# A change to a kernel

A Trainium2 kernel in raw Bass. Each change is traced through the code before it is run; then its result is given, and at the end why.

## The inputs

From the reference program:

~~~python
D_MODEL = 1024
BATCH = 1
SEQ = 512
DEPTH = 2
CHUNK = 64
Q_BLOCK = 128
D_RNN = 1024
N_RNN_BLOCKS = 8
RNN_BLOCK = D_RNN // N_RNN_BLOCKS
CONV_WIDTH = 4
LRU_C = 8.0
N_HEADS = 16
HEAD_DIM = 64
D_ATTN = N_HEADS * HEAD_DIM
D_FF = 2816
EPS = 1e-6
N_BRANCH = 2
OFF_LRU_X = 0
OFF_LRU_G = OFF_LRU_X + D_RNN
OFF_Q = OFF_LRU_G + D_RNN
OFF_K = OFF_Q + D_ATTN
OFF_V = OFF_K + D_ATTN
OFF_F = OFF_V + D_ATTN
OFF_GATE = OFF_F + N_HEADS
D_IN = OFF_GATE + N_BRANCH * D_MODEL
DEPTH_2 = 1
MEM_LEN = 256
NEG_INF = -1e30
CONV_WIDTH_2 = 512
CONV_KERNEL = 31
NSA_HEADS = 8
NSA_WIDTH = NSA_HEADS * HEAD_DIM
NSA_KV_GROUPS = 2
HEADS_PER_GROUP = NSA_HEADS // NSA_KV_GROUPS
KV_WIDTH = NSA_KV_GROUPS * HEAD_DIM
MIX_WIDTH = CONV_WIDTH_2 + NSA_WIDTH
ROT_DIM = HEAD_DIM // 4
ROPE_THETA = 500000.0
CMP_BLOCK = 32
CMP_STRIDE = 16
CMP_HIDDEN = 128
SEL_BLOCK = 64
N_SELECT = 16
N_LOCAL_SEL = 2
FORCED_SCORE = 1e9
WINDOW = 512
WIN_Q_BLOCK = 128
SEL_Q_CHUNK = 32
MEM_HEADS = 4
def setup_inputs(seed=0):
    out = dict(first_inputs(seed))
    for name, value in second_inputs(seed + 1).items():
        if name != "x":
            out[name + "_2"] = value
    return out
def setup_inputs(seed=0):
    import zlib
    import numpy as np
    out = dict(_drawn_inputs(seed))
    spreads = {}
    factors = {'g_ffn1': 4.264,
     'g_mix': 4.881,
     'b_gate': 8.0,
     'b_a': 8.0,
     'b_x': 8.0,
     'g_q': 8.0,
     'g_k': 8.0,
     'g_ffn2': 5.128,
     'mix_norm_g_2': 7.314,
     'conv_dw_b_2': 4.234,
     'conv_ln_g_2': 7.425,
     'conv_ln_b_2': 8.0,
     'cmp_pos_2': 8.0,
     'cmp_b1_2': 8.0,
     'cmp_b2_2': 8.0,
     'mem_q_norm_g_2': 8.0,
     'mem_kv_norm_g_2': 8.0,
     'peer_norm_g_2': 8.0,
     'peer_w_q_2': 4.932,
     'peer_sub_keys_2': 4.938,
     'peer_u_2': 5.479,
     'peer_v_2': 4.963,
     'final_norm_g_2': 2.819}
    for name, (base, spread) in spreads.items():
        noise = np.random.default_rng([zlib.crc32(name.encode()), seed]).standard_normal(out[name].shape)
        drawn = base * np.exp(spread * noise) if base else spread * noise
        out[name] = __import__('jax').numpy.asarray(drawn.astype(out[name].dtype))
    for name, factor in factors.items():
        out[name] = (out[name] * factor).astype(out[name].dtype)
    return out
~~~

## The kernel

This version passes the check below. Parts that the changes do not touch are left out, as marked.

~~~python
import numpy as np
import concourse.bass as bass
from concourse import mybir
from contextlib import ExitStack
F32 = mybir.dt.float32
F32R = mybir.dt.float32r
U32 = mybir.dt.uint32
I32 = mybir.dt.int32
ACT = mybir.ActivationFunctionType
ALU = mybir.AluOpType
AX = mybir.AxisListType
P = 128
D = 1024
S = 512
DC = D // P
# ... lines 16 to 18 left out
HEADS = 16
# ... lines 20 to 24 left out
PRM = {}
for _n, _w in (("g_ffn1", 8), ("g_mix", 8), ("g_ffn2", 8), ("b_gate", 16), ("conv_w", 32), ("conv_b", 8),
               ("b_a", 8), ("b_x", 8), ("lam", 8), ("b_f", 1), ("g_q", 1), ("g_k", 1)):
    PRM[_n] = (sum(w for _, w in PRM.values()), _w)
NPRM = sum(w for _, w in PRM.values())
LAYER_TILES = (("up", 22), ("down", 11), ("v", 1), ("lx", 4), ("lg", 1), ("wax", 1), ("lg", 3), ("lru", 8), ("f", 1),
               ("v", 3), ("qk", 8), ("attn", 8), ("wo", 4), ("up", 22), ("down", 11))
# ... lines 32 to 39 stand in the diff
        self.t, self.n, self.ph = 0, 0, 0
    def enter_layer(self, layer):
        self.base_q, self.base_n, self.base_ph = layer * (TL // 2), layer * PN_LAYER, layer * PHASES_LAYER
        self.t, self.n, self.ph = 0, 0, 0
    def leave_layers(self):
        assert (self.t, self.n, self.ph) == (TL, PN_LAYER, PHASES_LAYER), (self.t, self.n, self.ph)
        self.enter_layer(LAYERS)
class Tile:
    def __init__(self, cur, i, j, pairs):
        self.i, self.j = i, j
        self.k = i * 2 + j
        self.p = (cur.t + j) % 2
        self.t = cur.base_q * 2 + i * 2 + (cur.t + j)
        self.loads = cur.base_q + i + (cur.t + j) // 2
        self.next_p = 1 - self.p
        self.next_loads = cur.base_q + i + (cur.t + j + 1) // 2
        self.n = cur.base_n + i * (2 * pairs) + (cur.n + pairs * j)
        self.b = 2 * ((cur.n + pairs * j) % 2)
def one_tile(cur):
    tile = Tile(cur, 0, 0, 1)
    cur.t += 1
    cur.n += 1
    return tile
def tiles(eng, cur, count, pairs=1):
    half = count // 2
    if half > 1:
        with eng.Fori(0, half) as i:
            for j in (0, 1):
                yield Tile(cur, i, j, pairs)
    elif half:
        for j in (0, 1):
            yield Tile(cur, 0, j, pairs)
    if count % 2:
        yield Tile(cur, 0, count - 1, pairs)
    cur.t += count
    cur.n += count * pairs
# ... lines 76 to 80 left out
    def sem(self, name):
        if name not in self.sems:
            self.sems[name] = self.stack.enter_context(self.nc.semaphore(name))
        return self.sems[name]
def phase_end(c, eng, cur):
    eng.drain().then_inc(c.sem("phase_done"), 1)
    cur.ph += 1
    eng.wait_ge(c.sem("phase_done"), cur.base_ph * 3 + 3 * cur.ph)
    carry_wait(c, eng)
def carry_wait(c, eng):
    eng.sem_inc(c.sem("wait_carried"), 1)
def sp_weight_loads(c, sp, stream, first, count, between):
# ... lines 93 to 96 left out
    half = count // 2
# ... lines 98 to 109 left out
def act_split(c, act, t, p, loads):
    act.wait_ge(c.sem(f"w_loaded{p}"), loads * 16 + 16)
    act.wait_ge(c.sem("tile_done"), t + 1)
    for half in range(2):
        cols = slice(half * TILE // 2, (half + 1) * TILE // 2)
        c.nc.scalar.activation(c.WH[p][:, cols], c.RAW[p][:, cols], ACT.Copy).then_inc(c.sem("w_hi"), 1)
def dve_split(c, dve, t, p):
    for half in range(2):
# ... lines 118 to 121 left out
def act_next(c, act, tile):
    act_split(c, act, tile.t + 1, tile.next_p, tile.next_loads)
def dve_next(c, dve, tile):
    dve_split(c, dve, tile.t + 1, tile.next_p)
def pe_half(c, pe, t, half):
    pe.wait_ge(c.sem("w_split"), t * 2 + (half + 1))
def mm3(c, out, wh, wl, xh, xl, start, stop):
    c.nc.tensor.matmul(out, wh, xh, start=start, stop=False)
    c.nc.tensor.matmul(out, wh, xl, start=False, stop=False)
    return c.nc.tensor.matmul(out, wl, xh, start=False, stop=stop)
def pe_pair_tile(c, pe, tile, XH, XL, width=S):
    pe_half(c, pe, tile.t, 0)
    pe.wait_ge(c.sem("ps_done"), tile.n + 1)
    WH = c.WH[tile.p][:, :].rearrange("p (k m c) -> p k m c", k=DC, m=2)
    WL = c.WL[tile.p][:, :].rearrange("p (k m c) -> p k m c", k=DC, m=2)
    for k in range(DC):
        if k == DC // 2:
            pe_half(c, pe, tile.t, 1)
        for m in range(2):
            last = mm3(c, c.PB[:, tile.b + m, :width], WH[:, k, m, :], WL[:, k, m, :],
                       XH[:, k, :width], XL[:, k, :width], k == 0, k == DC - 1)
    last.then_inc(c.sem("tile_done"), 1)
# ... lines 144 to 148 left out
def act_raw(c, act, v, N, X, g, XH, chunks=range(DC), width=S, fresh=True):
# ... lines 150 to 154 left out
def dve_raw(c, dve, v, X, g, XH, XL, chunks=range(DC), width=S):
# ... lines 156 to 159 left out
            .then_inc(c.sem("xn_lo"), 1)
# ... lines 161 to 164 left out
        last = c.nc.gpsimd.tensor_tensor(N.SQ[:, 0, :width], N.SQ[:, 0, :width], N.SQ[:, k, :width], ALU.add)
# ... lines 166 to 168 left out
def pe_sum(c, pe, v, N, width=S, tokens=False):
    pe.wait_ge(c.sem("sq_sum"), v + 1)
    if tokens:
        for tb in range(width // P):
            c.nc.tensor.matmul(c.PB[:, 5, tb:tb + 1], N.SQ[:, 0, tb * P:tb * P + P], c.ONES[:, 0:1],
                               start=True, stop=True)
    c.nc.tensor.matmul(c.PB[:, 4, :width], c.ONES[:, :], N.SQ[:, 0, :width], start=True, stop=True)\
        .then_inc(c.sem("norm_sum"), 1)
# ... lines 177 to 190 left out
def act_chase(c, act, w, N, free, between=None):
    for k in range(DC):
        act.wait_ge(c.sem("nx_ready"), w * DC + (k + 1))
        free(k)
        c.nc.scalar.activation(c.XH[:, k, :], N.SQ[:, k, :], ACT.Copy).then_inc(c.sem("nx_hi"), 1)
        if k == 3 and between:
            between()
def dve_chase(c, dve, w, N, g, between=None):
    V = c.nc.vector
    def low(k):
        dve.wait_ge(c.sem("nx_hi"), w * DC + (k + 1))
        V.tensor_tensor(c.XL[:, k, :], N.SQ[:, k, :], c.XH[:, k, :].bitcast(F32), ALU.subtract)\
            .then_inc(c.sem("nx_lo"), 1)
    for k in range(DC):
        V.scalar_tensor_tensor(out=N.SQ[:, k, :], in0=c.X[:, k, :], scalar=g(k), in1=N.RB[:, :],
                               op0=ALU.mult, op1=ALU.mult).then_inc(c.sem("nx_ready"), 1)
# ... lines 207 to 212 left out
def pe_first_tile(c, pe, tile, lo, base, XH, XL, width=S, middle=None):
    pe_half(c, pe, tile.t, 0)
    pe.wait_ge(c.sem("ps_done"), tile.n + 1)
    WH = c.WH[tile.p][:, :].rearrange("p (k m c) -> p k m c", k=DC, m=2)
    WL = c.WL[tile.p][:, :].rearrange("p (k m c) -> p k m c", k=DC, m=2)
    for k in range(DC):
        pe.wait_ge(c.sem(lo), base + (k + 1))
        if k == DC // 2:
            pe_half(c, pe, tile.t, 1)
        for m in range(2):
            last = mm3(c, c.PB[:, tile.b + m, :width], WH[:, k, m, :], WL[:, k, m, :],
                       XH[:, k, :width], XL[:, k, :width], k == 0, k == DC - 1)
        if k == DC - 1:
            last.then_inc(c.sem("tile_done"), 1)
        if k == 2 and middle:
            middle()
def pe_raw_tokens(c, pe, cur, v, w, N):
    tile = one_tile(cur)
    pe_half(c, pe, tile.t, 0)
    pe.wait_ge(c.sem("ps_done"), tile.n + 1)
    pe.wait_ge(c.sem("x_new"), x_stage(v) * DC + DC)
    WH = c.WH[tile.p][:, :].rearrange("p (k c) -> p k c", k=DC)
    WL = c.WL[tile.p][:, :].rearrange("p (k c) -> p k c", k=DC)
    for k in range(DC):
        pe.wait_ge(c.sem("xn_lo"), v * DC + (k + 1))
# ... lines 238 to 243 left out
        last.then_inc(c.sem("chunk_used" if k < DC - 1 else "tile_done"), 1)
        if k == 2:
            pe_sum(c, pe, v, N, tokens=True)
def act_raw_tokens(c, act, tile, u, OUT):
    act.wait_ge(c.sem("tile_done"), tile.t + 3)
    act.wait_ge(c.sem("tok_ready"), u + 1)
    for tb, bank in enumerate((tile.b, tile.b + 1, 6, 7)):
        last = c.nc.scalar.activation(OUT[:, tb, :], c.PB[:, bank, :256], ACT.Copy, scale=c.RT[:, tb:tb + 1])
    last.then_inc(c.sem("ps_done"), 1)
def act_mix_head(c, act, cur, v, w, N, OUT):
# ... lines 254 to 256 left out
    def free(k):
        if k < DC - 1:
            act.wait_ge(c.sem("chunk_used"), w * (DC - 1) + (k + 1))
        else:
            act.wait_ge(c.sem("tile_done"), tile.t + 3)
# ... lines 262 to 267 left out
def up_tiles(eng, cur):
    yield one_tile(cur)
    for tile in tiles(eng, cur, FC - 1):
        tile.k = tile.k + 1
        yield tile
# ... lines 273 to 279 stand in the diff
    late = 2 * ((cur.n - 1) % 2)
    early = 2 - late
    for tile, k0 in down_tiles(pe, cur):
        WH = c.WH[tile.p][:, :].rearrange("p (k m c) -> p k m c", k=2, m=DC)
        WL = c.WL[tile.p][:, :].rearrange("p (k m c) -> p k m c", k=2, m=DC)
        pe.wait_ge(c.sem("h_lo"), f * FC + (tile.k * 2 + 2))
        def part(m, kk):
# ... lines 287 to 289 left out
        if k0 == FC // 2 - 1:
            pe_half(c, pe, tile.t, 1)
            for m in range(DC):
                part(m, 0)
                part(m, 1).then_inc(c.sem("x_part" if m < DC - 1 else "tile_done"), 1)
# ... lines 295 to 302 left out
                        pe.wait_ge(c.sem("ps_done"), end + 1)
# ... lines 304 to 306 left out
                        pe.wait_ge(c.sem("ps_done"), end + 2)
# ... lines 308 to 310 left out
        last.then_inc(c.sem("tile_done"), 1)
# ... lines 312 to 325 left out
def act_ffn(c, act, cur, f, v, first_down=None):
    N = c.NORM_FFN
    for tile in up_tiles(act, cur):
# ... lines 329 to 335 left out
        c.nc.scalar.activation(c.HH[:, tile.k, :], c.PROD[:, s, :], ACT.Copy).then_inc(c.sem("h_hi"), 1)
# ... lines 337 to 340 left out
def dve_ffn(c, dve, cur, f, v, first_down=None, low=None):
    V = c.nc.vector
    N = c.NORM_FFN
    for tile in up_tiles(dve, cur):
# ... lines 345 to 348 left out
        dve.wait_ge(c.sem("tile_done"), tile.t + 3)
        V.tensor_tensor(c.PB[:, 6 + s, :], c.PB[:, tile.b, :], N.RB[:, :], ALU.mult).then_inc(c.sem("up_scaled"), 1)
        V.tensor_tensor(c.PROD[:, s, :], c.PB[:, tile.b + 1, :], N.RB[:, :], ALU.mult).then_inc(c.sem("ps_done"), 1)
# ... lines 352 to 355 left out
        V.tensor_tensor(c.HL[:, tile.k, :], c.PROD[:, s, :], c.HH[:, tile.k, :].bitcast(F32),
                        ALU.subtract).then_inc(c.sem("h_lo"), 1)
# ... lines 358 to 365 left out
            dve.wait_ge(c.sem("tile_done"), tile.t + 3)
        xs = c.X[:, m, :]
        V.scalar_tensor_tensor(out=xs, in0=c.PB[:, m, :], scalar=0.5, in1=xs,
                               op0=ALU.mult, op1=ALU.add).then_inc(c.sem("x_new"), 1)
# ... lines 370 to 376 left out
def pe_lru(c, pe, cur, l):
# ... lines 378 to 382 left out
    for tile in tiles(pe, cur, 1, 0):
        pe_half(c, pe, tile.t, 1)
        WH = c.WH[tile.p][:, :].rearrange("p (g k c) -> p g k c", g=2, k=DC)
        WL = c.WL[tile.p][:, :].rearrange("p (g k c) -> p g k c", g=2, k=DC)
# ... lines 387 to 389 left out
            pe.wait_ge(c.sem("ps_done"), n + 1)
# ... lines 391 to 395 left out
        last.then_inc(c.sem("tile_done"), 1)
# ... lines 397 to 400 left out
def act_lru(c, act, cur, l):
    A = c.nc.scalar
    base = l * DC
    def gelu(tile, at):
        act.wait_ge(c.sem("tile_done"), tile.t + 3)
        act.wait_ge(c.sem("ps_done"), tile.n + 2)
        A.activation(c.LG[:, at:at + 2, :], c.PB[:, tile.b:tile.b + 2, :], ACT.Gelu_apprx_tanh)\
            .then_inc(c.sem("ps_done"), 1)
    def decay(k):
# ... lines 410 to 414 left out
        A.activation(c.AA[:, k, :], c.AA[:, k, :], ACT.Exp, scale=c.SPN[:, l, k:k + 1]).then_inc(c.sem("decay"), 1)
# ... lines 416 to 422 left out
    for k in range(4):
# ... lines 424 to 427 left out
        A.activation(c.YH[:, k * 2:k * 2 + 2, :], c.XR[:, k * 2:k * 2 + 2, :], ACT.Copy).then_inc(c.sem("conv_hi"), 1)
# ... lines 429 to 431 left out
    for tile in tiles(act, cur, 1, 0):
        act_next(c, act, tile)
        for k, n, b in wax_pairs(cur):
            if k < DC - 1:
                act.wait_ge(c.sem("gates_full"), l * (DC - 1) + k + 1)
            else:
                act.wait_ge(c.sem("tile_done"), tile.t + 3)
# ... lines 439 to 444 left out
                .then_inc(c.sem("ps_done"), 1)
# ... lines 446 to 454 left out
    for j in range(2):
        tile = one_tile(cur)
        act_next(c, act, tile)
        if j == 0:
            root(DC - 1)
# ... lines 460 to 473 stand in the diff
    base = l * DC
    w, b = PRM["conv_w"][0], PRM["conv_b"][0]
    at = PRM["g_mix"][0]
    dve_mix_head(c, dve, cur, l * 3 + 1, l, c.NORM_MIX, lambda k: c.PR[:, l, at + k:at + k + 1])
    for t in range(4):
# ... lines 479 to 482 left out
            dve.wait_ge(c.sem("ps_done"), tile.n + 2)
        dve.wait_ge(c.sem("tile_done"), tile.t + 3)
# ... lines 485 to 499 left out
        last.then_inc(c.sem("ps_done"), 1)
# ... lines 501 to 510 left out
            dve.wait_ge(c.sem("ps_done"), n + 3)
# ... lines 512 to 514 left out
    def one_less(k):
        dve.wait_ge(c.sem("decay"), base + k + 1)
        V.scalar_tensor_tensor(out=c.ZX[:, k, :], in0=c.ZX[:, k, :], scalar=1.0, in1=c.PB[:, 6 + k % 2, :],
                               op0=ALU.add, op1=ALU.mult).then_inc(c.sem("one_less"), 1)
# ... lines 519 to 523 left out
    def low(k):
        dve.wait_ge(c.sem("y_hi"), base + k + 1)
        return V.tensor_tensor(c.YL[:, k, :], c.PB[:, 6 + k % 2, :], c.YH[:, k, :].bitcast(F32), ALU.subtract)
# ... lines 527 to 534 left out
    for j in range(2):
# ... lines 536 to 540 left out
            dve.wait_ge(c.sem("ps_done"), lg.n + 3)
        for k in ((0, 1, 2, 3, 4, 5), (6, 7))[j]:
            V.tensor_tensor(c.PB[:, 6 + k % 2, :], c.ZX[:, k, :], c.LG[:, k, :], ALU.mult).then_inc(c.sem("lru_y"), 1)
            if k:
# ... lines 545 to 629 stand in the diff
def act_residual(c, act, cur, half_way=None):
    for j in range(4):
        act_next(c, act, one_tile(cur))
        if j == 1 and half_way:
            half_way()
def dve_residual(c, dve, cur, low=None, half_way=None):
    for j in range(4):
        tile = one_tile(cur)
        dve_next(c, dve, tile)
        dve.wait_ge(c.sem("tile_done"), tile.t + 3)
        xs = c.X[:, j * 2:j * 2 + 2, :]
        c.nc.vector.tensor_tensor(xs, xs, c.PB[:, tile.b:tile.b + 2, :], ALU.add).then_inc(c.sem("ps_done"), 1)
# ... lines 642 to 654 left out
def pe_steps(c, pe, st):
# ... lines 656 to 659 left out
    def turn(j):
        pe.wait_ge(c.sem("p_ready"), st.count + (j + 3))
        pe.wait_ge(c.sem("pt_copied"), st.count + (j + 1))
        for kb, w in blocks(st.steps[j]["nk"]):
            last = c.nc.tensor.transpose(c.PB[:w, 4 + j % 2, kb * P:kb * P + P],
                                         st.PM[:, j % 2, kb * P:kb * P + w], c.IDENT[:, :])
        last.then_inc(c.sem("pt_ready"), 1)
    def product(j):
        step = st.steps[j]
        pe.wait_ge(c.sem("pt_copied"), st.count + (j + 3))
        if step["nk"] <= 32:
            carry_wait(c, pe)
# ... lines 672 to 705 left out
def act_steps(c, act, st):
    for j, step in enumerate(st.steps):
# ... lines 708 to 710 left out
        c.nc.scalar.activation(st.PM[:, j % 2, :nk], c.PB[:, 6 + j % 2, :nk], ACT.Exp,
                               bias=c.NM[:, j % 2:j % 2 + 1], scale=1.0, accum_out=st.SUM[:, st.sums[j]:st.sums[j] + 1])\
            .then_inc(c.sem("p_ready"), 1)
PAIRS = HEADS // 2
JS = [(hh, qb) for hh in range(2) for qb in range(QB)]
def pe_values(c, pe, cur, count, XH, XL, tokens=S):
    for tile in tiles(pe, cur, count):
        pe_token_tile(c, pe, tile, XH, XL, tokens)
def pe_token_tile(c, pe, tile, XH, XL, tokens=S):
    pe_half(c, pe, tile.t, 0)
    pe.wait_ge(c.sem("ps_done"), tile.n + 1)
    WH = c.WH[tile.p][:, :].rearrange("p (k c) -> p k c", k=DC)
    WL = c.WL[tile.p][:, :].rearrange("p (k c) -> p k c", k=DC)
# ... lines 724 to 730 left out
    last.then_inc(c.sem("tile_done"), 1)
# ... lines 732 to 735 left out
        act.wait_ge(c.sem("tile_done"), tile.t + 3)
# ... lines 737 to 739 left out
        last.then_inc(c.sem("ps_done"), 1)
def pe_forget(c, pe, cur):
    for tile in tiles(pe, cur, 1, 2):
        pe_half(c, pe, tile.t, 1)
        pe.wait_ge(c.sem("ps_done"), tile.n + 1)
        WH = c.WH[tile.p][:, :DC * P].rearrange("p (k c) -> p k c", k=DC)
        WL = c.WL[tile.p][:, :DC * P].rearrange("p (k c) -> p k c", k=DC)
# ... lines 747 to 749 left out
        last.then_inc(c.sem("tile_done"), 1)
# ... lines 751 to 754 left out
    V = c.nc.vector
# ... lines 756 to 764 left out
    V = c.nc.vector
# ... lines 766 to 768 left out
        V.scalar_tensor_tensor(out=q, in0=q, scalar=1.0 / m, in1=z2, op0=ALU.add, op1=ALU.mult)
        dve.drain()
    V.scalar_tensor_tensor(out=q, in0=q, scalar=1.0, in1=z, op0=ALU.add, op1=ALU.mult)
# ... lines 772 to 777 left out
def dve_forget(c, dve, cur, l):
    V = c.nc.vector
    F = c.FW
    for tile in tiles(dve, cur, 1, 2):
        dve_next(c, dve, tile)
        dve.wait_ge(c.sem("tile_done"), tile.t + 3)
        col = PRM["b_f"][0]
        V.tensor_scalar(F[:, 0, :], c.PB[:, tile.b, :], c.PR[:, l, col:col + 1], None, ALU.add)\
            .then_inc(c.sem("ps_done"), 2)
# ... lines 787 to 796 left out
    V.scalar_tensor_tensor(out=F[:, 0, :], in0=F[:, 4, :], scalar=-2.0, in1=F[:, 0, :], op0=ALU.mult, op1=ALU.add)
# ... lines 798 to 809 left out
def pe_attention(c, pe, cur, l):
    pe_forget(c, pe, cur)
    pe_values(c, pe, cur, 3, c.XH, c.XL)
    def head_sums(i, b):
        pe.wait_ge(c.sem("qk_sq"), l * PAIRS + i + 1)
# ... lines 815 to 817 left out
    def attend(i, b, n):
        pe.wait_ge(c.sem("qk_ready"), l * PAIRS + i + 1)
        def step(hh, qb):
            def scores(S):
                nk = P * qb + P
                c.nc.tensor.matmul(S[:, :nk], c.QZ[hh][:, qb * P:qb * P + P], c.KZ[hh][:, :nk],
                                   start=True, stop=False)
                return c.nc.tensor.matmul(S[:, nk - P:nk], c.IDR[:, :], c.CAUSALR[:, :], start=False, stop=True)
            return {"nk": P * qb + P, "scores": scores,
                    "values": lambda kb: c.V[:, kb, bass.ds(i * P + hh * HD, HD)],
                    "out": c.PB[:, b, qb * P + hh * HD:qb * P + hh * HD + HD]}
        pe_steps(c, pe, Steps((l * PAIRS + i) * 8, [step(*x) for x in JS], (c.PM, c.PT, c.SUM)))
    def turn(i, b):
        pe.wait_ge(c.sem("o_ready"), l * PAIRS + i + 1)
        for qb in range(QB):
            last = c.nc.tensor.transpose(c.PB[:, b + 1, qb * P:qb * P + P], c.OQ[:, qb, :], c.IDENT[:, :])
# ... lines 834 to 842 stand in the diff
        elif kind == "act":
            act_next(c, eng, tile)
        else:
            dve_next(c, eng, tile)
        if tile_work:
            tile_work(tile)
    def step(i, before, tile):
        project(tile)
        attend(i, before.b, before.n)
        outputs(i, before.b)
        norm(i + 1, tile.b)
    first = Tile(cur, 0, 0, 1)
    project(first)
    norm(0, first.b)
    with eng.Fori(0, PAIRS // 2 - 1) as i:
        for j in (1, 2):
            step(i * 2 + (j - 1), Tile(cur, i, j - 1, 1), Tile(cur, i, j, 1))
    tile, before = Tile(cur, 0, PAIRS - 1, 1), Tile(cur, 0, PAIRS - 2, 1)
    step(PAIRS - 2, before, tile)
# ... lines 862 to 868 stand in the diff
    act_forget(c, act, cur, l)
    act_values(c, act, cur)
    base = l * PAIRS
    def squares(tile):
        act.wait_ge(c.sem("tile_done"), tile.t + 3)
        c.nc.scalar.activation(c.SQ2[:, :, :], c.PB[:, tile.b:tile.b + 2, :], ACT.Square).then_inc(c.sem("qk_sq"), 1)
    def roots(i, b):
        act.wait_ge(c.sem("qk_sum"), base + i + 1)
        c.nc.scalar.activation(c.RS2[:, :, :], c.PB[:, 6:8, :], ACT.Sqrt, bias=c.EPSC[:, 0:1], scale=1.0 / HD)\
            .then_inc(c.sem("qk_root"), 1)
    def attend(i, b, n):
        act_steps(c, act, Steps((base + i) * 8, [{"nk": P * qb + P} for hh, qb in JS], (c.PM, c.PT, c.SUM),
                                [qb * 2 + hh for hh, qb in JS]))
# ... lines 882 to 889 stand in the diff
    dve_next(c, dve, one_tile(cur))
    base = l * PAIRS
    def norm(i, b):
        dve.wait_ge(c.sem("qk_root"), base + i + 1)
        V.reciprocal(c.RS2[:, :, :], c.RS2[:, :, :])
        dve.drain()
        for hh in range(2):
            own, other = slice(hh * HD, hh * HD + HD), slice(HD - hh * HD, P - hh * HD)
            V.scalar_tensor_tensor(out=c.QZ[hh][own, :], in0=c.PB[own, b, :], scalar=c.GQ8[own, l, 0:1],
                                   in1=c.RS2[own, 0, :], op0=ALU.mult, op1=ALU.mult)
            col = PRM["g_k"][0]
            V.scalar_tensor_tensor(out=c.KZ[hh][own, :], in0=c.PB[own, b + 1, :], scalar=c.PR[own, l, col:col + 1],
                                   in1=c.RS2[own, 1, :], op0=ALU.mult, op1=ALU.mult)
            last = V.tensor_scalar(c.QZ[hh][other, :], c.CQ[other, :], c.HMASK[other, bass.ds(i * 2 + hh, 1)], None,
                                   ALU.mult)
        last.then_inc(c.sem("qk_ready"), 1)
    def attend(i, b, n):
        dve_steps(c, dve, Steps((base + i) * 8, [{"nk": P * qb + P} for hh, qb in JS], (c.PM, c.PT, c.SUM)))
        V.reciprocal(c.SUM[:, 0:8], c.SUM[:, 0:8])
        dve.drain()
        dve.wait_ge(c.sem("pv_done"), (base + i) * 8 + 10)
        V.tensor_tensor(c.OQ[:, :, :].rearrange("p q (h d) -> p (q h) d", h=2),
                        c.PB[:, b, :].rearrange("p (e d) -> p e d", d=HD),
                        c.SUM[:, 0:8].unsqueeze(2).to_broadcast([P, 8, HD]), ALU.mult).then_inc(c.sem("o_ready"), 1)
    def outputs(i, b):
        dve.wait_ge(c.sem("ot_hi"), base + i + 1)
# ... lines 916 to 922 stand in the diff
NCONST = sum(w for _, w in CONSTS.values())
def constants():
    t = np.zeros((P, NCONST), np.float32)
    def put(name, a):
        at, w = CONSTS[name]
# ... lines 928 to 935 left out
def allocate(c):
    c.PB = c.stack.enter_context(c.nc.psum_tensor("PB", [P, 8, S], F32))
    c.X = c.sb("X", [P, DC, S])
    c.XH, c.XL = c.sb("XH", [P, DC, S], F32R), c.sb("XL", [P, DC, S], F32R)
    c.RAW = [c.sb(f"RAW{i}", [P, TILE]) for i in range(2)]
    c.WH = [c.sb(f"WH{i}", [P, TILE], F32R) for i in range(2)]
    c.WL = [c.sb(f"WL{i}", [P, TILE], F32R) for i in range(2)]
    c.PR = c.sb("PR", [P, LAYERS, NPRM])
# ... lines 944 to 958 left out
    with ExitStack() as s:
        c.HH, c.HL = c.sb("HH", [P, FC, S], F32R, s), c.sb("HL", [P, FC, S], F32R, s)
        c.SIL, c.PROD = c.sb("SIL", [P, 2, S], F32, s), c.sb("PROD", [P, 2, S], F32, s)
        c.NORM_FFN = Norm(c.SQ, c.RS, c.sb("RBF", [P, S], F32, s))
    with ExitStack() as y:
# ... lines 964 to 970 stand in the diff
        with ExitStack() as s:
            c.SG2 = c.sb("SG2", [P, 4, S], F32, s)
            c.MH, c.ML = c.sb("MH", [P, DC, S], F32R, s), c.sb("ML", [P, DC, S], F32R, s)
        with ExitStack() as s:
            c.V = c.sb("V", [P, QB, D], F32, s)
# ... lines 976 to 984 left out
def sp_setup(c, sp, d):
    sp.dma_start(c.PR[:, :, :], d["params"]).then_inc(c.sem("params_loaded"), 16)
# ... lines 987 to 993 left out
    for name in ("tile_done", "ps_done", "p_ready", "pt_copied", "pv_done", "pt_ready", "gm_full", "gm_copied",
                 "picked", "top_done", "turn_copied"):
# ... lines 996 to 1001 left out
def prm(c, name):
    at, w = PRM[name]
# ... lines 1004 to 1007 left out
def act_decay_setup(c, act, l):
# ... lines 1009 to 1012 left out
    c.nc.scalar.activation(c.CAUSALR[:, :], c.CAUSAL[:, :], ACT.Copy).then_inc(c.sem("mask_hi"), 1)
# ... lines 1014 to 1019 left out
def dve_decay_setup(c, dve, l):
    V = c.nc.vector
    L = c.LW
    at, w = PRM["lam"]
# ... lines 1024 to 1031 left out
    V.scalar_tensor_tensor(out=L[:, 0, :], in0=L[:, 4, :], scalar=2.0, in1=L[:, 0, :], op0=ALU.mult, op1=ALU.add)
# ... lines 1033 to 1036 left out
    at, w = PRM["g_q"]
    V.tensor_scalar(c.GQ8[:, l, :], c.PR[:, l, at:at + w], HD ** -0.5, None, ALU.mult)
    dve.drain().then_inc(c.sem("decay_ready"), 1)
def layer_gain(c, l, name):
    at = PRM[name][0]
    return lambda k: c.PR[:, l, at + k:at + k + 1]
def pe_layer(c, pe, cur, l):
    pe_ffn(c, pe, cur, l * 2, l * 3)
# ... lines 1045 to 1052 stand in the diff
    act_ffn(c, act, cur, l * 2, l * 3, lambda: act_decay_setup(c, act, l))
# ... lines 1054 to 1060 stand in the diff
def dve_layer(c, dve, cur, l):
    dve_raw(c, dve, l * 3, c.X, layer_gain(c, l, "g_ffn1"), c.XH, c.XL)
    dve_ffn(c, dve, cur, l * 2, l * 3, lambda: dve_decay_setup(c, dve, l),
# ... lines 1064 to 1070 stand in the diff
def pool_layer(c, pool, l):
    pool_sum(c, pool, l * 3, c.NORM_FFN)
    pool_sum(c, pool, l * 3 + 1, c.NORM_MIX)
    pool_sum(c, pool, l * 3 + 2, c.NORM_FFN)
# ... lines 1075 to 1105 left out
def constants2():
    t = np.zeros((P, NCONST2), np.float32)
    def put(name, a):
        at, w = CONSTS2[name]
        t[:, at:at + w] = a
    rot_dim = HD // 4
    half = rot_dim // 2
# ... lines 1113 to 1128 left out
def p2(c, name, a=0, n=None):
    at, w = PRM2[name]
    return c.PR2[:, at + a:at + (w if n is None else a + n)]
def c2(c, name):
    at, w = CONSTS2[name]
# ... lines 1134 to 1215 left out
def pe_gate_tile(c, pe, tile):
    pe_half(c, pe, tile.t, 1)
    pe.wait_ge(c.sem("ps_done"), tile.n + 1)
    WH = c.WH[tile.p][:, :DC * 24].rearrange("p (k c) -> p k c", k=DC)
    WL = c.WL[tile.p][:, :DC * 24].rearrange("p (k c) -> p k c", k=DC)
# ... lines 1221 to 1224 left out
    last.then_inc(c.sem("tile_done"), 1)
def pe_proj2(c, pe, cur):
# ... lines 1227 to 1245 left out
    for kv in range(2):
        for half in range(2):
# ... lines 1248 to 1251 left out
                pe.wait_ge(c.sem("ps_done"), cur.base_n + cur.n + kv + 1)
            WH = c.WH[tile.p][:, :].rearrange("p (r c) -> p r c", r=16)
# ... lines 1254 to 1260 left out
            last.then_inc(c.sem("tile_done"), 1)
# ... lines 1262 to 1283 left out
        last = c.nc.tensor.matmul(c.PB[:N_CMP, 7, P + g * HD:P + g * HD + HD], c.HDN[:, 1, g, :N_CMP], p2(c, "cmp_w2v"),
                                  start=True, stop=True)
# ... lines 1286 to 1295 left out
        act.wait_ge(c.sem("tile_done"), tile.t + 3)
        act.wait_ge(c.sem("ps_done"), tile.n + 1)
# ... lines 1298 to 1300 left out
        act.wait_ge(c.sem("tile_done"), tile.t + 3)
        act.wait_ge(c.sem("ps_done"), tile.n + 2)
        A.activation(c.QRAW[:, tile.k * 2:tile.k * 2 + 2, :], c.PB[:, tile.b:tile.b + 2, :], ACT.Copy,
                     scale=HD ** -0.5).then_inc(c.sem("ps_done"), 1)
# ... lines 1305 to 1309 left out
        act.wait_ge(c.sem("tile_done"), tile.t + 3)
        A.activation(c.KVC[:, :, :S], c.PB[:, tile.b:tile.b + 2, :], ACT.Copy).then_inc(c.sem("ps_done"), 1)
# ... lines 1312 to 1317 left out
            act.wait_ge(c.sem("tile_done"), tile.t + 3)
            A.activation(c.T2[:, 2 * n:2 * n + 2, :], c.PB[:, tile.b:tile.b + 2, :], ACT.Copy)\
                .then_inc(c.sem("ps_done"), 1)
# ... lines 1321 to 1323 left out
        act.wait_ge(c.sem("tile_done"), tile.t + 3)
        A.activation(c.GT[:, :, :], c.PB[:, tile.b, :QB * 24].rearrange("p (t c) -> p t c", t=QB), ACT.Sigmoid)\
            .then_inc(c.sem("ps_done"), 1)
    for kv in range(2):
        for half in range(2):
# ... lines 1329 to 1331 left out
        act.wait_ge(c.sem("tile_done"), tile.t + 3)
        b = 2 * ((cur.n + kv) % 2)
        A.activation(c.HT[:N_WIN, kv, :, :], c.PB[:N_WIN, b:b + 2, :P], ACT.Copy).then_inc(c.sem("ps_done"), 1)
# ... lines 1335 to 1357 left out
    V = c.nc.vector
# ... lines 1359 to 1370 left out
    for part in (PI2_A, PI2_B, PI2_C):
        V.scalar_tensor_tensor(out=T[:, 0, :], in0=T[:, 1, :], scalar=-part, in1=T[:, 0, :], op0=ALU.mult, op1=ALU.add)
# ... lines 1373 to 1382 left out
    V = c.nc.vector
# ... lines 1384 to 1411 left out
            .then_inc(c.sem("ps_done"), 1)
# ... lines 1413 to 1452 left out
        V.scalar_tensor_tensor(out=c.YC[:, k, :], in0=c.PB[:, 4, :], scalar=-1.0 / 512, in1=c.YC[:, k, :],
                               op0=ALU.mult, op1=ALU.add)
# ... lines 1455 to 1469 left out
        V.scalar_tensor_tensor(out=c.YC[:, k, :], in0=c.YC[:, k, :], scalar=c.PR2[:, g:g + 1], in1=c.SGB[:, 0, :],
                               op0=ALU.mult, op1=ALU.mult)
# ... lines 1472 to 1474 left out
        last = V.tensor_scalar(c.YC[:, k, :], c.YC[:, k, :], c.PR2[:, b:b + 1], None, ALU.add)
# ... lines 1476 to 1493 left out
        def step(br, hh, qb):
            nk = nsa_nk(br, qb)
            Q = (c.QZC if br == 0 else c.QZR)[hh]
            K = (c.KC, c.KS, c.KW)[br]
            def scores(SB):
                c.nc.tensor.matmul(SB[:, :nk], Q[:, qb * P:qb * P + P], K[:, g, :nk], start=True, stop=False)
                if br == 0:
                    return c.nc.tensor.matmul(SB[:, :32], c.IDENT[:, :], c2(c, "cmask")[:, qb * 32:qb * 32 + 32],
                                              start=False, stop=True)
                return c.nc.tensor.matmul(SB[:, nk - P:nk], c.IDR[:, :], c.CAUSALR[:, :], start=False, stop=True)
            def values(kb):
                if br == 0:
                    return c.VC[:32, g, :]
                return c.VSW[:, kb, bass.ds(g * HD + (br - 1) * P, HD)]
            return {"nk": nk, "scores": scores, "values": values,
                    "out": c.PB[:, br, qb * P + hh * HD:qb * P + hh * HD + HD]}
# ... lines 1510 to 1524 left out
    V = c.nc.vector
# ... lines 1526 to 1566 left out
def pe_mem_kv(c, pe, cur):
    N = c.NORM_MEM
    pe_first_tile(c, pe, one_tile(cur), "xn_lo", (V2 + 1) * DC, c.XHM, c.XLM, MEM,
                  lambda: pe_sum(c, pe, V2 + 1, N, MEM, True))
# ... lines 1571 to 1578 left out
def act_mem_kv(c, act, cur):
    N = c.NORM_MEM
# ... lines 1581 to 1594 left out
def dve_mem_kv(c, dve, cur):
    N = c.NORM_MEM
# ... lines 1597 to 1615 left out
        def step(qb):
            def scores(SB):
                for k in range(2):
                    last = c.nc.tensor.matmul(SB[:, :MEM], c.MQS[:, k, qb * P:qb * P + P],
                                              c.MK[:, bass.ds(h * 2 + k, 1), :].rearrange("p a b -> p (a b)"),
                                              start=k == 0, stop=k == 1)
                return last
            return {"nk": MEM, "scores": scores, "values": lambda kb: c.MV[:, kb, bass.ds(h * MHD, MHD)],
                    "out": c.PB[:, qb // 2, (qb % 2) * MHD:(qb % 2) * MHD + MHD]}
# ... lines 1625 to 1761 left out
def dve_choose(c, dve, cur):
# ... lines 1763 to 1797 left out
    G = c.RGT[:, :, :].rearrange("p t (h k) -> p (t h) k", h=PH)
# ... lines 1799 to 1813 left out
def pool_choose(c, pool):
    G = c.nc.gpsimd
# ... lines 1816 to 1890 left out
def pool_gates(c, pool):
    G = c.nc.gpsimd
# ... lines 1893 to 2143 left out
def by_chunks(w, chunks):
    k = w.shape[0] // P
    return np.stack([w[:, a:a + P].reshape(k, P, P) for a in chunks], 2).transpose(1, 0, 2, 3).reshape(P, -1)
# ... lines 2147 to 2152 left out
OFF_LX, OFF_LG, OFF_Q, OFF_K, OFF_V, OFF_F, OFF_GATE = 0, 1024, 2048, 3072, 4096, 5120, 5136
def layer_tiles(a, l):
    w_in = a["w_in"][l]
    def ffn(n):
        up, down = a[f"w_up{n}"][l], a[f"w_down{n}"][l]
        return ([by_chunks(up, (j * P, F_FF + j * P)) for j in range(FC)]
# ... lines 2159 to 2172 stand in the diff
        f4[:, r:r + HEADS] = f
    wax = np.stack([a["w_a"][l], a["w_x"][l]]).transpose(2, 0, 1, 3).reshape(P, -1)
    value = [by_columns(w_in, OFF_V + j * 256) for j in range(4)]
    out = ffn(1) + value[:1]
    out += [by_chunks(w_in, (OFF_LX + j * 256, OFF_LX + j * 256 + P)) for j in range(4)]
# ... lines 2178 to 2200 left out
def second_tiles(a):
    w = a["w_in_2"][0]
    A, B, Q, KC_, VC_, KS_, VS_, KW_, VW_, G = np.cumsum([0, 512, 512, 512, 128, 128, 128, 128, 128, 128])
# ... lines 2204 to 2210 left out
    gates = w[:, G:G + 24].reshape(D, 4, 2, 3).transpose(0, 1, 3, 2).reshape(D, 24)
# ... lines 2212 to 2270 left out
~~~

## The check

Each version is built for the chip and then run in the instruction-level simulator with its race detector on. The run must end, and the outputs must be finite and agree with the reference within bounds. A version can fail by a data race, a semaphore race, a deadlock, NaN or inf, wrong values, a read of memory that it has not written, or a refusal by the build. The simulator fills memory that was never written with NaN and refuses most reads of bytes that still belong to an earlier tile.

## Change 1, to the kernel above

~~~diff
--- before.py
+++ after.py
@@ -32,8 +32,8 @@
 TL = sum(n for _, n in LAYER_TILES)
 TL_PAD = TL % 2
 TL += TL_PAD
-PN_LAYER = 22 + 1 + 4 + 4 + 8 + 8 + 3 + 2 + 8 + 8 + 4 + 22
-PHASES_LAYER = 3
+PN_LAYER = 22 + 1 + 4 + 4 + 8 + 8 + 3 + 2 + 8 + 7 + 4 + 22
+PHASES_LAYER = 1
 class Cursor:
     def __init__(self):
         self.base_q, self.base_n, self.base_ph = 0, 0, 0
@@ -273,7 +273,8 @@
 def pe_ffn(c, pe, cur, f, v):
     first = one_tile(cur)
     pe.wait_ge(c.sem("x_new"), x_stage(v) * DC + (first.b + 2))
-    pe_first_tile(c, pe, first, "xn_lo", v * DC, c.XH, c.XL, middle=lambda: pe_sum(c, pe, v, c.NORM_FFN))
+    pe_first_tile(c, pe, first, "xn_lo", v * DC, c.XH, c.XL)
+    pe_sum(c, pe, v, c.NORM_FFN)
     for tile in tiles(pe, cur, FC - 1):
         pe_pair_tile(c, pe, tile, c.XH, c.XL)
     end = cur.base_n + cur.n
@@ -460,14 +461,13 @@
         for k in ((0, 1, 2, 3, 4, 5), (6, 7))[j]:
             act.wait_ge(c.sem("lru_y"), base + k + 1)
             A.activation(c.YH[:, k, :], c.PB[:, 6 + k % 2, :], ACT.Copy).then_inc(c.sem("y_hi"), 1)
-        act_gate(c, act, tile, l, 0, j, j * 2)
-    for j in range(2):
-        act_next(c, act, one_tile(cur))
-    for j in range(4):
+        act_gate(c, act, tile, l, 0, j)
+    for j in (2, 3):
         tile = one_tile(cur)
         act_next(c, act, tile)
-        if j < 2:
-            act_gate(c, act, tile, l, 0, j, 4 + j * 2)
+        act_gate(c, act, tile, l, 0, j)
+    for j in range(4):
+        act_next(c, act, one_tile(cur))
     phase_end(c, act, cur)
 def dve_lru(c, dve, cur, l):
     V = c.nc.vector
@@ -545,85 +545,101 @@
                 low(k - 1)
                 dve.drain()
     low(DC - 1).then_inc(c.sem("y_lo"), 1)
-    for half in range(2):
-        for j in range(4):
-            if half or j >= 2:
-                tile = one_tile(cur)
-                dve_next(c, dve, tile)
-                if j >= 2:
-                    dve_gated_output(c, dve, tile, 0, j, half * 4 + (j - 2) * 2)
+    for j in (2, 3):
+        dve_next(c, dve, one_tile(cur))
+    for j in range(4):
+        tile = one_tile(cur)
+        dve_next(c, dve, tile)
+        dve_gated_output(c, dve, tile, 0, j)
     phase_end(c, dve, cur)
-def four_tiles(cur, i):
+OWN_BANK = 4
+def own_bank_tile(cur):
+    tile = Tile(cur, 0, 0, 0)
+    cur.t += 1
+    return tile
+def pe_gated_lru(c, pe, cur, l):
+    for tile in tiles(pe, cur, 4):
+        pe_pair_tile(c, pe, tile, c.XH, c.XL)
+    pe.wait_ge(c.sem("y_lo"), l + 1)
+    for tile in tiles(pe, cur, 4):
+        pe_pair_tile(c, pe, tile, c.YH, c.YL)
+    phase_end(c, pe, cur)
+def pe_gated(c, pe, cur, l):
+    for tile in tiles(pe, cur, 2):
+        pe_pair_tile(c, pe, tile, c.XH, c.XL)
+    for tile in tiles(pe, cur, 4):
+        pe_pair_tile(c, pe, tile, c.YH, c.YL)
+    tile = one_tile(cur)
+    pe_half(c, pe, tile.t, 0)
+    pe.wait_ge(c.sem("ps_done"), tile.n + 1)
+    WH = c.WH[tile.p][:, :].rearrange("p (k m c) -> p k m c", k=DC, m=2)
+    WL = c.WL[tile.p][:, :].rearrange("p (k m c) -> p k m c", k=DC, m=2)
+    for k in range(DC):
+        if k % 2 == 0:
+            pe.wait_ge(c.sem("mix_lo"), l * 4 + (k // 2 + 1))
+        if k == DC // 2:
+            pe_half(c, pe, tile.t, 1)
+        for m in range(2):
+            last = mm3(c, c.PB[:, tile.b + m, :], WH[:, k, m, :], WL[:, k, m, :], c.MH[:, k, :], c.ML[:, k, :],
+                       k == 0, k == DC - 1)
+    last.then_inc(c.sem("tile_done"), 1)
+    for tile in tiles(pe, cur, 3):
+        pe_pair_tile(c, pe, tile, c.MH, c.ML)
+def gate_home(c, j):
+    at = (2 * j + 6) % DC
+    return c.SG[:, at:at + 2, :]
+def act_sigmoid(c, act, t, b, l, branch, j):
+    act.wait_ge(c.sem("tile_done"), t + 3)
+    for m in range(2):
+        at = PRM["b_gate"][0] + branch * DC + j * 2 + m
+        last = c.nc.scalar.activation(gate_home(c, j)[:, m, :], c.PB[:, b + m, :], ACT.Sigmoid,
+                                      bias=c.PR[:, l, at:at + 1])
+    return last
+def act_gate(c, act, tile, l, branch, j):
+    act.wait_ge(c.sem("ps_done"), tile.n + 2)
+    act_sigmoid(c, act, tile.t, tile.b, l, branch, j).then_inc(c.sem("ps_done"), 1)
+def act_gated(c, act, cur, l, first):
+    act_next(c, act, own_bank_tile(cur))
+    act.wait_ge(c.sem("ps_done"), first.n + 2)
+    act_sigmoid(c, act, first.t + 1, OWN_BANK, l, 1, 1).then_inc(c.sem("ps_done"), 1)
+    for j in (2, 3):
+        tile = one_tile(cur)
+        act_next(c, act, tile)
+        act_gate(c, act, tile, l, 1, j)
     for j in range(4):
-        yield j, Tile(cur, i * 2, j, 1)
-def pe_gated_lru(c, pe, cur, l):
-    with pe.Fori(0, 2) as i:
-        for j, tile in four_tiles(cur, i):
-            if j < 2:
-                pe_pair_tile(c, pe, tile, c.XH, c.XL)
-            else:
-                pe.wait_ge(c.sem("y_lo"), l + 1)
-                pe_pair_tile(c, pe, tile, c.YH, c.YL)
-    cur.t += 8
-    cur.n += 8
-    phase_end(c, pe, cur)
-def pe_gated(c, pe, cur):
-    for i in range(2):
-        for j, tile in four_tiles(cur, i):
-            if j >= 2:
-                pe_pair_tile(c, pe, tile, c.YH, c.YL)
-            elif i or j:
-                pe_pair_tile(c, pe, tile, c.XH, c.XL)
-    cur.t += 8
-    cur.n += 8
-    phase_end(c, pe, cur)
-def act_gate(c, act, tile, l, branch, j, chunk):
-    act.wait_ge(c.sem("tile_done"), tile.t + 3)
-    act.wait_ge(c.sem("ps_done"), tile.n + 2)
-    for m in range(2):
-        at = chunk + (PRM["b_gate"][0] + branch * DC + m)
-        last = c.nc.scalar.activation(c.SG[:, j * 2 + m, :], c.PB[:, tile.b + m, :], ACT.Sigmoid,
-                                      bias=c.PR[:, l, bass.ds(at, 1)])
-    last.then_inc(c.sem("ps_done"), 1)
-def act_gated(c, act, cur, l):
-    with act.Fori(0, 2) as i:
-        for j, tile in four_tiles(cur, i):
-            act_next(c, act, tile)
-            if j < 2:
-                act_gate(c, act, tile, l, 1, j, i * 4 + j * 2)
-    cur.t += 8
-    cur.n += 8
-    for k in range(0, DC, 4):
-        act.wait_ge(c.sem("mix_out"), l * 2 + (k // 4 + 1))
-        c.nc.scalar.activation(c.MH[:, k:k + 4, :], c.M[:, k:k + 4, :], ACT.Copy).then_inc(c.sem("mix_hi"), 1)
-    phase_end(c, act, cur)
-def dve_gated_output(c, dve, tile, branch, j, chunk):
+        act_next(c, act, one_tile(cur))
+        act.wait_ge(c.sem("mix_out"), l * 4 + (j + 1))
+        c.nc.scalar.activation(c.MH[:, j * 2:j * 2 + 2, :], c.M[:, j * 2:j * 2 + 2, :], ACT.Copy)\
+            .then_inc(c.sem("mix_hi"), 1)
+def dve_gated_output(c, dve, tile, branch, j):
     V = c.nc.vector
     dve.wait_ge(c.sem("ps_done"), tile.n + 2)
     dve.wait_ge(c.sem("tile_done"), tile.t + 3)
-    M = c.M[:, bass.ds(chunk, 2), :]
-    gate = c.SG[:, (j - 2) * 2:(j - 2) * 2 + 2, :]
+    M = c.M[:, j * 2:j * 2 + 2, :]
     if branch == 0:
-        V.tensor_tensor(M, c.PB[:, tile.b:tile.b + 2, :], gate, ALU.mult).then_inc(c.sem("ps_done"), 1)
+        V.tensor_tensor(M, c.PB[:, tile.b:tile.b + 2, :], gate_home(c, j), ALU.mult).then_inc(c.sem("ps_done"), 1)
     else:
-        part = c.SG2[:, (j - 2) * 2:(j - 2) * 2 + 2, :]
-        V.tensor_tensor(part, c.PB[:, tile.b:tile.b + 2, :], gate, ALU.mult).then_inc(c.sem("ps_done"), 1)
-        dve.drain()
-        V.tensor_tensor(M, M, part, ALU.add)
+        part = c.SG2[:, (j % 2) * 2:(j % 2) * 2 + 2, :]
+        V.tensor_tensor(part, c.PB[:, tile.b:tile.b + 2, :], gate_home(c, j), ALU.mult).then_inc(c.sem("ps_done"), 1)
+        dve.drain()
+        V.tensor_tensor(M, M, part, ALU.add).then_inc(c.sem("mix_out"), 1)
 def dve_gated(c, dve, cur, l):
-    with dve.Fori(0, 2) as i:
-        for j, tile in four_tiles(cur, i):
-            dve_next(c, dve, tile)
-            if j >= 2:
-                dve_gated_output(c, dve, tile, 1, j, i * 4 + (j - 2) * 2)
-        dve.drain().then_inc(c.sem("mix_out"), 1)
-    cur.t += 8
-    cur.n += 8
-    for k in range(0, DC, 4):
-        dve.wait_ge(c.sem("mix_hi"), l * 2 + (k // 4 + 1))
-        c.nc.vector.tensor_tensor(c.ML[:, k:k + 4, :], c.M[:, k:k + 4, :], c.MH[:, k:k + 4, :].bitcast(F32),
-                                  ALU.subtract)
-    phase_end(c, dve, cur)
+    def low(j):
+        dve.wait_ge(c.sem("mix_hi"), l * 4 + (j + 1))
+        c.nc.vector.tensor_tensor(c.ML[:, j * 2:j * 2 + 2, :], c.M[:, j * 2:j * 2 + 2, :],
+                                  c.MH[:, j * 2:j * 2 + 2, :].bitcast(F32), ALU.subtract).then_inc(c.sem("mix_lo"), 1)
+    dve_next(c, dve, one_tile(cur))
+    dve_next(c, dve, own_bank_tile(cur))
+    for j in (2, 3):
+        dve_next(c, dve, one_tile(cur))
+    for j in range(4):
+        tile = one_tile(cur)
+        dve_next(c, dve, tile)
+        dve_gated_output(c, dve, tile, 1, j)
+        if j:
+            low(j - 1)
+        dve.drain()
+    low(3)
 def pe_residual(c, pe, cur, YH, YL):
     for tile in tiles(pe, cur, 4):
         pe_pair_tile(c, pe, tile, YH, YL)
@@ -834,9 +850,23 @@
         last.then_inc(c.sem("ot_ready"), 1)
     def gate_tile():
         pe_pair_tile(c, pe, Tile(cur, 0, PAIRS, 1), c.XH, c.XL)
-    pair_schedule(c, pe, cur, "pe", head_sums, attend, turn, last_work=gate_tile)
-    phase_end(c, pe, cur)
-def pair_schedule(c, eng, cur, kind, norm, attend, outputs, tile_work=None, last_work=None):
+    def last_turn(i, b):
+        t = Tile(cur, 0, PAIRS + 1, 0)
+        WH = c.WH[t.p][:, :].rearrange("p (k m c) -> p k m c", k=DC, m=2)
+        WL = c.WL[t.p][:, :].rearrange("p (k m c) -> p k m c", k=DC, m=2)
+        for k in range(DC):
+            if k in (0, DC // 2):
+                pe_half(c, pe, t.t, k // (DC // 2))
+            if k == DC // 2:
+                turn(i, b)
+            for m in range(2):
+                last = mm3(c, c.PB[:, OWN_BANK + m, :], WH[:, k, m, :], WL[:, k, m, :], c.XH[:, k, :], c.XL[:, k, :],
+                           k == 0, k == DC - 1)
+        last.then_inc(c.sem("tile_done"), 1)
+    pair_schedule(c, pe, cur, "pe", head_sums, attend, turn, last_work=gate_tile, last_outputs=last_turn)
+    one_tile(cur)
+    own_bank_tile(cur)
+def pair_schedule(c, eng, cur, kind, norm, attend, outputs, tile_work=None, last_work=None, last_outputs=None):
     def project(tile):
         if kind == "pe":
             pe_pair_tile(c, eng, tile, c.XH, c.XL)
@@ -862,7 +892,7 @@
     if last_work:
         last_work()
     attend(PAIRS - 1, tile.b, tile.n)
-    outputs(PAIRS - 1, tile.b)
+    (last_outputs or outputs)(PAIRS - 1, tile.b)
     cur.t += PAIRS
     cur.n += PAIRS
 def act_attention(c, act, cur, l):
@@ -882,8 +912,14 @@
     def outputs(i, b):
         act.wait_ge(c.sem("ot_ready"), base + i + 1)
         c.nc.scalar.activation(c.YH[:, i, :], c.PB[:, b + 1, :], ACT.Copy).then_inc(c.sem("ot_hi"), 1)
-    pair_schedule(c, act, cur, "act", roots, attend, outputs, squares)
-    phase_end(c, act, cur)
+    first_gate = Tile(cur, 0, PAIRS, 1)
+    def last_outputs(i, b):
+        act_sigmoid(c, act, first_gate.t, first_gate.b, l, 1, 0)
+        outputs(i, b)
+    pair_schedule(c, act, cur, "act", roots, attend, outputs, squares,
+                  last_work=lambda: act_next(c, act, first_gate), last_outputs=last_outputs)
+    one_tile(cur)
+    act_gated(c, act, cur, l, first_gate)
 def dve_attention(c, dve, cur, l):
     V = c.nc.vector
     dve_forget(c, dve, cur, l)
@@ -916,7 +952,7 @@
         V.tensor_tensor(c.YL[:, i, :], c.PB[:, b + 1, :], c.YH[:, i, :].bitcast(F32), ALU.subtract)\
             .then_inc(c.sem("ps_done"), 1)
     pair_schedule(c, dve, cur, "dve", norm, attend, outputs)
-    phase_end(c, dve, cur)
+    dve_gated(c, dve, cur, l)
 CONSTS = {}
 for _n, _w in (("ident", 128), ("ones", 128), ("ones_head", 128), ("causal", 128), ("head_mask", 16)):
     CONSTS[_n] = (sum(w for _, w in CONSTS.values()), _w)
@@ -964,7 +1000,7 @@
         c.YH, c.YL = c.sb("YH", [P, DC, S], F32R, y), c.sb("YL", [P, DC, S], F32R, y)
         with ExitStack() as s:
             c.ZX, c.XR, c.LG, c.AA = (c.sb(n, [P, DC, S], F32, s) for n in ("ZX", "XR", "LG", "AA"))
-            c.SG = c.AA[:, 0:4, :]
+            c.SG = c.AA
             c.VT = c.sb("VT", [P, QB, 256], F32, s)
             c.NORM_MIX = Norm(c.SQ, c.RS, c.sb("RBX", [P, S], F32, s))
         c.M = c.sb("M", [P, DC, S], F32, y)
@@ -1045,8 +1081,7 @@
     pe_lru(c, pe, cur, l)
     pe.wait_ge(c.sem("mask_hi"), l + 1)
     pe_attention(c, pe, cur, l)
-    pe_gated(c, pe, cur)
-    pe_residual(c, pe, cur, c.MH, c.ML)
+    pe_gated(c, pe, cur, l)
     pe_ffn(c, pe, cur, l * 2 + 1, l * 3 + 2)
 def act_layer(c, act, cur, l):
     act_raw(c, act, l * 3, c.NORM_FFN, c.X, layer_gain(c, l, "g_ffn1"), c.XH)
@@ -1054,7 +1089,6 @@
     act_raw(c, act, l * 3 + 1, c.NORM_MIX, c.X, layer_gain(c, l, "g_mix"), c.XH)
     act_lru(c, act, cur, l)
     act_attention(c, act, cur, l)
-    act_gated(c, act, cur, l)
     act_residual(c, act, cur)
     act_raw(c, act, l * 3 + 2, c.NORM_FFN, c.X, layer_gain(c, l, "g_ffn2"), c.XH)
     act_ffn(c, act, cur, l * 2 + 1, l * 3 + 2)
@@ -1064,7 +1098,6 @@
             lambda ks: dve_raw(c, dve, l * 3 + 1, c.X, layer_gain(c, l, "g_mix"), c.XH, c.XL, ks))
     dve_lru(c, dve, cur, l)
     dve_attention(c, dve, cur, l)
-    dve_gated(c, dve, cur, l)
     dve_residual(c, dve, cur,
                  lambda ks: dve_raw(c, dve, l * 3 + 2, c.X, layer_gain(c, l, "g_ffn2"), c.XH, c.XL, ks))
     dve_ffn(c, dve, cur, l * 2 + 1, l * 3 + 2)
@@ -2159,14 +2192,9 @@
                 + [down[i * 256:i * 256 + 256].reshape(2, P, D).transpose(1, 0, 2).reshape(P, -1)
                    for i in range(FC // 2)])
     def gated(branch, w):
-        out = []
-        for half in (0, 2):
-            for j in (half, half + 1):
-                g = OFF_GATE + branch * D + j * 256
-                out.append(by_chunks(w_in, (g, g + P)))
-            for j in (half, half + 1):
-                out.append(by_chunks(w, (j * 256, j * 256 + P)))
-        return out
+        gates = [OFF_GATE + branch * D + j * 256 for j in range(4)]
+        return ([by_chunks(w_in, (g, g + P)) for g in gates]
+                + [by_chunks(w, (j * 256, j * 256 + P)) for j in range(4)])
     f = w_in[:, OFF_F:OFF_F + HEADS]
     f4 = np.zeros((D, P), f.dtype)
     for r in (0, 32, 64, 96):
~~~

### Trace

1. Hunks in order.
   - Constants: `PN_LAYER` 8 becomes 7, `PHASES_LAYER` 3 becomes 1.
   - `pe_ffn`: `pe_sum` moves behind the first up tile (bank 4, `norm_sum`).
   - `act_lru`/`dve_lru`: all four gates, then four outputs, in `gate_home` slots of `SG`.
   - New `own_bank_tile` (banks 4 and 5), `pe_gated`, `act_gated`, `dve_gated`; semaphores `mix_out`, `mix_hi`, `mix_lo`.
   - `pe_attention`: `last_turn` runs a weight tile around `turn`. `pair_schedule` gains `last_outputs`.
   - `act_attention`: first sigmoid and `act_next` move inside. `dve_attention`: `phase_end` becomes `dve_gated`.
   - Allocation: `SG` is all of `AA`. The layer functions drop the separate gated calls. Host `gated` lists four gate tiles, then four outputs.

2. Counters. Formerly three phase ends per layer (lru, attention, gated); now only lru keeps one, so 1 is right. The attn group has 8 tiles, one of them with `Tile(cur, 0, 0, 0)` and no `cur.n`, so 7 is right. `pe_gated` advances t by 2+4+1+3 = 10, and `one_tile` plus `own_bank_tile` add 2: 12 = attn 8 + wo 4. On ScalarE: 1+1+2+4 = 8, then `act_residual` 4. VectorE gives the same. Closed.

3. Weight order. Host: gates 0..3, outputs 0..3. LRU on PE: four XH tiles, four YH tiles. Branch 1: tile 8 of the pair cursor is gate 0, tile 9 gate 1, then gates 2 and 3, then outputs. This agrees.

4. `pe_sum` later in `pe_ffn`: does the first tile need its result? That tile waits on `xn_lo`, `ps_done`, `x_new` and `w_split`. The printed consumer of the sum is `N.RB`, used after `tile_done`. The raw low chunks carry no printed wait on the norm. No cycle shows here.

5. LRU gates. `gate_home`: j=0 gives AA[6:8], 1 gives AA[0:2], 2 gives AA[2:4], 3 gives AA[4:6]. `decay` uses AA[k], and the first gate waits only on `ps_done` and `tile_done` in its own text. For j=0, ScalarE has already waited `lru_y` up to k=5 only. Could the scan of chunks 6 and 7 still read AA[6:8]? The lines at 519 to 534 and 536 to 540 that order the scan are left out, so this stays open and does not carry the verdict.

6. Bank use in `last_turn`. `turn` in `pe_steps` transposes into banks 4 and 5, and `product(j)` waits `pt_copied >= st.count + (j + 3)`. For j=7 that is st.count+10, all eight copies with the offset of two. The last product is behind that wait, so banks 4 and 5 are free when the gate matmuls begin. Pair 7's banks are not touched by them. Closed.

7. `ps_done` for the merged tile. Let n8 be `first_gate.n`. Sigmoid 1 waits n8+2: pair 7 released. Its single increment releases both the tile of n8 and the own-bank tile. Gate 2 has n8+1 and waits n8+2 on PE; gate 3 has n8+2 and waits n8+3, the merged increment. Both sigmoids are on ScalarE, a strict FIFO queue. Counts fit.

8. Who splits the weights of tile 9? Take the pair cursor as zero at pair 0. `dve_next` calls `dve_split(c, dve, tile.t + 1, tile.next_p)`. In `pair_schedule` on VectorE, `project(first)` is tile 0 and splits 1; loop trips i=0, 1, 2 project tiles 1 to 6, splitting 2 to 7; `project(tile)` with j = PAIRS-1 = 7 splits tile 8. VectorE's call is `pair_schedule(c, dve, cur, "dve", norm, attend, outputs)`: no `last_work`, no `last_outputs`. After tile 8's split it therefore runs norm(7), attend(7), outputs(7). Only then does `dve_gated` reach `dve_next(c, dve, one_tile(cur))`, with tile 8, which splits tile 9.

9. What does PE require of tile 9? `last_turn` builds `Tile(cur, 0, PAIRS + 1, 0)`, t = 9, since `cur.t += PAIRS` comes later. At k=0 it executes `pe_half(c, pe, t.t, k // (DC // 2))`, that is `wait_ge(w_split, 9*2 + 1)` = 19 relative to the cursor. Splits of tiles 0 to 8 give 18. At k=4 it waits for 20, and only after that calls `turn(i, b)`.

10. Can VectorE pass `outputs(7)` before `turn(7)`? It begins `dve.wait_ge(c.sem("ot_hi"), base + i + 1)`, base+8. `ot_hi` is raised by ScalarE's `outputs`, behind `act.wait_ge(c.sem("ot_ready"), base + i + 1)`, also base+8. `ot_ready` comes from `last.then_inc(c.sem("ot_ready"), 1)` inside PE's `turn`, once per pair. After pair 6 both semaphores stand at base+7. The chain is: PE waits `w_split` 19, VectorE waits `ot_hi` base+8, ScalarE waits `ot_ready` base+8, PE has not issued `turn(7)`.

11. Could something else raise `w_split`? ScalarE's `act_split` raises `w_hi`, not `w_split`; its early `act_next(c, act, first_gate)` produces only the high half of tile 9. The body of `dve_split` is left out, but PE multiplies with WL, which is VectorE's part. An extra split ahead would require another `dve_next`, and each is tied to a cursor tile whose number fixes what it splits. In the old code tile 9 was also split by `dve_gated`, after `outputs(7)`, but PE asked for it only after `turn(7)`. The cycle is new and does not depend on timing.

12. Memory after the cycle, briefly. `M` takes ZX's place; SG2 8 KiB, MH 16 KiB, ML 16 KiB follow, so ML chunks 4:6 and 6:8 lie on AA[0:2] and AA[2:4], homes of gates 1 and 2. `low(2)` runs after outputs 1 and 2, and `low(3)` last, with a `dve.drain()` in between each time, so those uses are ordered. The sigmoid of gate 0 into AA[6:8] during attention overlaps whatever lines 976 to 984 place there; those lines are left out.

13. Weighing. The three-engine cycle occurs in layer 0 at the last pair, on every schedule. The open questions of AA[6:8] are only possible and rest on unseen lines. The forecast is that PE, VectorE and ScalarE stop waiting on each other at `last_turn`.

Verdict before the run: it deadlocks (chance of passing: 5 in 100).

### Result

The version deadlocked.

~~~text
DeadlockException: Deadlock detected!
simulate(): machine quiescent with 42 timeline(s) still parked — deadlock:
  core 0 I-13332: parked on SemWait { wait: SyncWait { sync_type: semaphore, id: 218, ant_name: Some("ot_hi"), wait_mode: sem_ge_reg, wait_value: None, wait_reg: Some("DVE_tmp_12147") }, receive_overhead_ns: 7 }
  core 0 I-15249: parked on SemWait { wait: SyncWait { sync_type: semaphore, id: 110, ant_name: Some("w_split"), wait_mode: sem_ge_reg, wait_value: None, wait_reg: Some("SP_tmp_71") }, receive_overhead_ns: 0 }
  core 0 I-208: parked on SemWait { wait: SyncWait { sync_type: semaphore, id: 113, ant_name: Some("sq_ready"), wait_mode: sem_ge_reg, wait_value: None, wait_reg: Some("Pool_tmp_205") }, receive_overhead_ns: 8 }
  core 0 I-4294: parked on SemWait { wait: SyncWait { sync_type: semaphore, id: 110, ant_name: Some("w_split"), wait_mode: sem_ge_reg, wait_value: None, wait_reg: Some("PE_tmp_4291") }, receive_overhead_ns: 29 }
[cut]
~~~

## Trying a fix

Steps 8 to 10 found this: the message parks VectorE (`DVE_tmp_12147`) on `ot_hi` and PE (`PE_tmp_4291`) on `w_split`; the rest is cut. VectorE must split gate tile 9 before `outputs(7)`. Using `last_work` mirrors ScalarE's early `act_next`; `dve_gated` must then skip that tile's split.

~~~diff
--- before.py
+++ after.py
@@ -629,5 +629,5 @@
         c.nc.vector.tensor_tensor(c.ML[:, j * 2:j * 2 + 2, :], c.M[:, j * 2:j * 2 + 2, :],
                                   c.MH[:, j * 2:j * 2 + 2, :].bitcast(F32), ALU.subtract).then_inc(c.sem("mix_lo"), 1)
-    dve_next(c, dve, one_tile(cur))
+    one_tile(cur)
     dve_next(c, dve, own_bank_tile(cur))
     for j in (2, 3):
@@ -952,5 +952,7 @@
         V.tensor_tensor(c.YL[:, i, :], c.PB[:, b + 1, :], c.YH[:, i, :].bitcast(F32), ALU.subtract)\
             .then_inc(c.sem("ps_done"), 1)
-    pair_schedule(c, dve, cur, "dve", norm, attend, outputs)
+    first_gate = Tile(cur, 0, PAIRS, 1)
+    pair_schedule(c, dve, cur, "dve", norm, attend, outputs,
+                  last_work=lambda: dve_next(c, dve, first_gate))
     dve_gated(c, dve, cur, l)
 CONSTS = {}
~~~

VectorE now raises `w_split` to 20, relative to the pair cursor, before `attend(7)`. ScalarE supplies the high half at the same place and needs only tile 7 finished, so no new cycle forms. Tiles 10 onward keep their split order and the cursor totals are unchanged. The main risk is a hidden race or overlap: gate 0's sigmoid writes AA[6:8] during attention, where the left-out allocations may lie. The rotated gate homes make that less likely. Chance of passing: 83 in 100.

The patched version passed the check.

The run confirms that the cycle is gone and that no other fault was reported; the patched version was not run on a chip. The patch cures the fault by giving tile 9's low half before `attend(7)`, and no part of the change is undone. One word of the forecast is too strong: ScalarE "needs only tile 7 finished", while `act_split` also waits for `w_loaded`, so the tile's load must have landed. The words "the rest is cut" also say too much: two more printed lines park SP on `w_split` and Pool on `sq_ready`. ScalarE's wait is not among the printed lines and is read from the code. That a `dve_split` raises `w_split` by two is inferred from its `for half in range(2)` loop and from the counts in `pe_half`, since the rest of its body is left out.

## Why change 1 failed

The deciding rule comes from the code: an in-order stream cannot reach work behind a wait that this work must satisfy. Before the change PE asked for tile 9 in `pe_gated`, after `turn(7)` and the phase end, so a split behind `outputs(7)` was early enough. A chip would hang too; the Trainium skill's page "Debugging Trainium Hangs" names unsatisfiable semaphore waits as a cause.

The trace in hindsight. The forecast was right. Steps 8 to 10 decided it, and their counts 18, 19, 20 and base+8 recount correctly. Step 8 skips work in one place: "After tile 8's split it therefore runs norm(7), attend(7), outputs(7)"; `attend` and `outputs` of pair 6 run between that split and `norm(7)`. Step 1 also lists too much as new: `pe_gated`, `act_gated`, `dve_gated`, `mix_out` and `mix_hi` stand in the removed lines too and are rewritten or recounted, while `own_bank_tile` and `mix_lo` are new. Its words "The layer functions drop the separate gated calls" hold for `act_layer` and `dve_layer` only: `pe_layer` still calls `pe_gated`, now with `l`, and drops `pe_residual`. The finding is unaffected.

Steps 4, 5, 6, 11 and 12 lean partly on left-out lines: the norm consumers, the scan order, the order in `pe_steps`, the body of `dve_split`, and the later allocations. The patched version keeps those lines and passed with the race detector on, so no fault was reported there.

To carry over. When an engine is made to wait for another engine's work ahead of a handoff such as `turn`, check that the other engine does this work (here, the split of the weight tile) before any wait of its own that depends on that handoff.
